# A change to a kernel

A Trainium2 kernel in Tile for eight cores. Each change is traced through the code before it is run; then its result is given, and at the end why.

## The inputs

From the reference program:

~~~python
D_MODEL = 1024
BATCH = 1
SEQ = 512
DEPTH = 2
F32 = jnp.float32
N_MIXERS = 4
N_META = 16
EXPAND = 2
D_INNER = EXPAND * D_MODEL
RMS_EPS = 1e-6
LN_EPS = 1e-5
ROPE_THETA = 10000.0
Q_BLOCK = 128
HY_SHORT = 3
HY_EMB = 33
HY_BANDS = (HY_EMB - 1) // 2
HY_HIDDEN = 64
HY_SHORT_DECAY_PCT = 0.3
HY_LONG_DECAY_PCT = 1.5
HY_DECAY_TARGET = 1e-2
HY_FILTER_EPS = 1e-6
DA_HEAD_DIM = 64
DA_V_DIM = 2 * DA_HEAD_DIM
DA_HEADS = D_INNER // DA_V_DIM
DA_QK = DA_HEADS * 2 * DA_HEAD_DIM
DA_NORM_EPS = 1e-5
GDN_HEAD_DIM = 128
GDN_V_HEADS = D_INNER // GDN_HEAD_DIM
GDN_K_HEADS = GDN_V_HEADS // 2
GDN_QK = GDN_K_HEADS * GDN_HEAD_DIM
GDN_SHORT = 3
GDN_CHUNK = 64
CF_WIDTH = 31
N_A = (DEPTH + 3) // N_MIXERS
N_B = (DEPTH + 2) // N_MIXERS
N_C = (DEPTH + 1) // N_MIXERS
N_D = DEPTH // N_MIXERS
kernel_name = "hybrid_bidir_interleaved_encoder"
~~~

## The kernel

This version passes the check below. Parts that the changes do not touch are left out, as marked.

~~~python
import contextlib
import math
import numpy as np
import ml_dtypes
from concourse import mybir
import concourse.bass as bass
AF = mybir.ActivationFunctionType
OP = mybir.AluOpType
AX = mybir.AxisListType
BF = mybir.dt.bfloat16
F32 = mybir.dt.float32
GROUPS = [list(range(8))]
T = 528
NM = 16
NX = 512
NFFT = 2 * T
NF = T + 1
D = 1024
CH = 256
LAM_INIT = 0.8 - 0.6 * math.exp(-0.3)
# ... lines 21 to 26 left out
def _tables():
    bf = ml_dtypes.bfloat16
    idx = np.arange(NF, dtype=np.int64)
    ang = 2.0 * np.pi * ((idx[:, None] * idx[None, :]) % NFFT) / NFFT
    cs = np.stack([np.cos(ang), np.sin(ang)], axis=1)
    main = np.ascontiguousarray(cs[:512].reshape(4, 128, 2, NF).transpose(1, 0, 2, 3)).astype(bf)
    tail = np.ascontiguousarray(cs[512:]).astype(bf)
    tl = np.linspace(0.0, 1.0, T, dtype=np.float32)[:, None].astype(np.float64)
    w = 2.0 * math.pi * np.arange(T)[:, None] / T
    bands = np.linspace(1e-4, 15.0, 16, dtype=np.float32)[None, :].astype(np.float64)
    z = np.concatenate([tl, np.cos(bands * w), -np.sin(bands * w)], axis=1).T
    z2 = np.concatenate([
        np.concatenate([z[:, 0:256], z[:, 512:528]], axis=1),
        np.concatenate([z[:, 256:512], z[:, 512:528]], axis=1)], axis=0).astype(np.float32)
    mx = math.log(1e-2) / 0.3
    mn = math.log(1e-2) / 1.5
    deltas = np.abs(np.linspace(mn, mx, 2048, dtype=np.float32)).astype(np.float32)[None, :]
    pc = np.zeros((128, 10), np.float32)
    wf = np.full(640, 2.0 / NFFT)
    wf[0] = 1.0 / NFFT
    wf[528] = 1.0 / NFFT
    tpad = np.zeros(640)
    tpad[:T] = tl[:, 0]
    for k in range(5):
        pc[:, k] = -tpad[k * 128:(k + 1) * 128]
        pc[:, 5 + k] = wf[k * 128:(k + 1) * 128]
    order = np.concatenate([np.concatenate([16 + r * 64 + np.arange(64), 2 * r + np.arange(2)]) for r in range(8)])
    inv = 10000.0 ** (-np.arange(0, 64, 2, dtype=np.float64) / 64)
    a = order[None, :] * inv[:, None]
# ... lines 56 to 88 stand in the diff
    with tc.sbuf_pool(name="cst", bufs=1) as cst, tc.psum_pool(name="mm", bufs=3) as pmm, \
            tc.psum_pool(name="sm", bufs=2) as psm:
        def mm_tile(shape, dt=F32):
            return pmm.tile(shape, dt, name="mmt", tag="mmt")
        def sm_tile(shape, dt=F32):
            return psm.tile(shape, dt, name="smt", tag="smt")
        hp = stack.enter_context(tc.sbuf_pool(name="hy", bufs=1))
# ... lines 96 to 104 stand in the diff
        prow = cst.tile([128, 128], BF, name="prow")
        delb = hp.tile([128, CH], F32, name="delb")
# ... lines 107 to 148 stand in the diff
        ssl = bass.ds(spid * CH, CH)
        wsrc = ins["hy_w_in"][0].rearrange("(k p) (s c) -> s p k c", p=128, s=4)
        def load_win(s):
            for hk in range(2):
                SP.dma_start(out=win[:, s, 4 * hk:4 * hk + 4, :], in_=wsrc[s, :, 4 * hk:4 * hk + 4, ssl])
        load_win(2)
        load_win(1)
        for k in range(4):
            SP.dma_start(out=tab[:, k, :, :], in_=d_main[:, k, :, :])
        SP.dma_start(out=tabt[:], in_=d_tail[:])
# ... lines 159 to 161 left out
        SP.dma_start(out=hown[0:64, :], in_=x[0, bass.ds(spid * 64, 64), :])
        SP.dma_start(out=hown[64:66, :], in_=ins["meta"][bass.ds(spid * 2, 2), :])
        wout = cst.tile([128, 2, D], BF, name="wout")
        SP.dma_start(out=wout[:], in_=ins["hy_w_out"][0].rearrange("(k p) n -> p k n", p=128))
        dwin = cst.tile([128, 4, 8, CH], BF, name="dwin")
        dsrc = ins["da_w_in"][0].rearrange("(k p) (s c) -> s p k c", p=128, s=4)
        for s in range(4):
            for hk in range(2):
                SP.dma_start(out=dwin[:, s, 4 * hk:4 * hk + 4, :], in_=dsrc[s, :, 4 * hk:4 * hk + 4, ssl])
        rope = cst.tile([128, 2080], BF, name="rope")
        SP.dma_start(out=rope[:], in_=d_rope[:])
        dwout = cst.tile([128, 2, D], BF, name="dwout")
# ... lines 174 to 187 stand in the diff
        V.tensor_copy(out=par[:], in_=prp[:])
        def col(r):
# ... lines 190 to 195 stand in the diff
        V.tensor_copy(out=w23f[:], in_=w23b[:])
        fsc = hp.tile([128, 4], F32, name="fsc")
        V.tensor_scalar_mul(fsc[:, 3:4], col(R_FR), 1.0 / (2.0 * math.pi))
        for i in range(3):
            V.tensor_tensor(fsc[:, i:i + 1], fsc[:, 3:4], col(R_B1 + i), OP.mult)
        hd_prev = None
        hdn3 = hp.tile([128, 272], BF, name="hdn3")
# ... lines 203 to 209 stand in the diff
            k_ = hp.tile([128, 272], F32, name=f"fk{i}")
            V.tensor_scalar(a_[:], ps[:], fsc[:, 3:4], fsc[:, i:i + 1], OP.mult, OP.add)
            V.tensor_scalar(k_[:], a_[:], MAGIC, MAGIC, OP.add, OP.subtract)
# ... lines 213 to 247 stand in the diff
        hcol = [(0, 0), (0, 128), (1, 0), (1, 128), (0, 256)]
        for k in range(5):
            n = 128 if k < 4 else NM
            h, c0 = hcol[k]
            ps = sm_tile([128, 2, CH])
            PE.matmul(ps[:n].rearrange("p a b -> p (a b)"), lhsT=hdn3[64 * h:64 * h + 64, c0:c0 + n],
                      rhs=w4[64 * h:64 * h + 64].rearrange("p a b -> p (a b)"), start=True, stop=True)
# ... lines 255 to 275 left out
        def proj(w, s, h, dst):
            for hf in range(2):
                for k in range(8):
                    PE.matmul(dst[:, hf, 0:264], lhsT=w[:, s, k, h * 128:(h + 1) * 128],
                              rhs=yT[:, k, hf * 264:(hf + 1) * 264], start=(k == 0), stop=(k == 7))
        ub = {}
        st = {}
        def stream(s, h, eng):
            ps = mm_tile([128, 2, 512])
            proj(win, s, h, ps)
            u = hp.tile([128, 530], BF, name=f"u{s}{h}")
# ... lines 287 to 296 stand in the diff
        vx = [None, None]
        vxs = [None, None]
        vxT = hp.tile([128, 5, CH], BF, name="vxT")
        vps = None
        for h in range(2):
            stream(2, h, V)
# ... lines 303 to 327 left out
        for f in range(5):
# ... lines 329 to 339 left out
            V.tensor_tensor(pa[:m], vs[:m], Hs[:m, f, 0, :].unsqueeze(1).broadcast_to([m, 2, CH]), OP.mult)
            V.tensor_tensor(pb[:m], vs[:m], Hs[:m, f, 1, :].unsqueeze(1).broadcast_to([m, 2, CH]), OP.mult)
            V.tensor_tensor(Y[:m, f, 0], pa[:m, 0], pb[:m, 1], OP.subtract)
            V.tensor_tensor(Y[:m, f, 1], pa[:m, 1], pb[:m, 0], OP.add)
        gate = [None, None]
        for h in range(2):
            stream(0, h, V)
# ... lines 347 to 353 stand in the diff
        yg = cst.tile([128, 2, 8, 66], BF, name="yg")
        for h in range(2):
            ps = mm_tile([128, 2, 512])
            for hf in range(2):
                i = 0
                for f in range(5):
# ... lines 360 to 364 left out
            cv = hp.tile([128, T], BF, name=f"cv{h}")
            V.scalar_tensor_tensor(cv[:].rearrange("p (a b) -> p a b", a=2), ps[:, :, 0:264], rn[:, h:h + 1],
                                   vxs[h][:].rearrange("p (a b) -> p a b", a=2), OP.mult, OP.add)
            V.tensor_tensor(yg[:, h, :, 0:64], cv[:, NM:T].rearrange("p (r t) -> p r t", r=8),
                            gate[h][:, NM:T].rearrange("p (r t) -> p r t", r=8), OP.mult)
            V.tensor_tensor(yg[:, h, :, 64:66], cv[:, 0:NM].rearrange("p (r t) -> p r t", r=8),
# ... lines 371 to 376 stand in the diff
            PE.transpose(pshT[:, k, :], hown[:, k * 128:(k + 1) * 128], ident[:66, :66])
        V.tensor_copy(out=hT[:], in_=pshT[:])
        g1 = dp.tile([128, 8, 66], BF, name="g1")
# ... lines 380 to 386 stand in the diff
                j = 4 * q + jj
                ps = mm_tile([128, 2, 512])
                for hf in range(2):
                    for h in range(2):
                        PE.matmul(ps[:, hf, 0:264], lhsT=wout[:, h, j * 128:(j + 1) * 128],
# ... lines 392 to 501 stand in the diff
            A.activation(raw[:].rearrange("p (a b) -> p a b", a=2), ps[:, :, 0:264], AF.Copy)
            pv = sm_tile([128, 5, 128], BF)
            for k in range(5):
                n = 128 if k < 4 else NM
                PE.transpose(pv[:n, k, :], raw[:, k * 128:k * 128 + n], ident)
# ... lines 507 to 598 stand in the diff
~~~

## The check

Each version is built for the chip and then run in the instruction-level simulator with its race detector on. The run must end, and the outputs must be finite and agree with the reference within bounds. A version can fail by a data race, a semaphore race, a deadlock, NaN or inf, wrong values, a read of memory that it has not written, or a refusal by the build. The simulator fills memory that was never written with NaN and refuses most reads of bytes that still belong to an earlier tile. Tile gives a tile its slot at its first write; tiles of one tag take their slots in the order in which the code first writes them, while other ready work may be reordered; a deadlock over slots is found when the kernel is built.

## Change 1, to the kernel above

~~~diff
--- before.py
+++ after.py
@@ -56,33 +56,52 @@
     c, s = np.cos(a), np.sin(a)
     cosk = np.concatenate([c, c, c, c], axis=0)
     sink = np.concatenate([-s, s, -s, s], axis=0)
-    xcols = np.concatenate([r * 66 + np.arange(64) for r in range(8)])
+    xcols = np.concatenate([r * 66 + b * 16 + np.arange(16) for b in range(4) for r in range(8)])
     cosq, sinq = cosk[:, xcols] * 0.125, sink[:, xcols] * 0.125
     rope = np.concatenate([cosk, sink, cosq, sinq], axis=1).astype(bf)
     ident = np.eye(128)
     perm = np.zeros((128, 128))
     for p in range(128):
         perm[p ^ 32, p] = 1.0
-    fold = np.zeros((128, 128))
+    pi = np.arange(128)
+    fold = (pi[:, None] % 32 == pi[None, :] % 32).astype(np.float32)
+    sel = np.zeros((128, 2, 32))
     for p in range(128):
-        fold[p, p % 64] = 1.0
-        fold[p, p % 64 + 64] = 1.0
-    mats = np.concatenate([ident, perm, np.ones((128, 128))], axis=1).astype(bf)
-    return main, tail, z2, deltas, pc, rope, mats, fold.astype(np.float32)
+        for b in range(2):
+            sel[p, b, b * 16 + p % 16] = 1.0
+    mats = np.concatenate([ident, perm, np.ones((128, 128)), sel.reshape(128, 64)], axis=1).astype(bf)
+    cf = np.zeros((128, 10 + 128 + 272), np.float32)
+    cf[:, 0:10] = pc
+    cf[:, 10:138] = fold
+    cf[:66, 138:] = z2
+    return main, tail, deltas, cf, rope, mats
 def kernel(tc, ins, outs):
     nc = tc.nc
     V, A, P, PE, SP = nc.vector, nc.scalar, nc.gpsimd, nc.tensor, nc.sync
     out = outs[0]
     ins = {k: v[tuple(slice(None) for _ in v.shape)] for k, v in ins.items()}
-    main_np, tail_np, z2_np, del_np, pc_np, rope_np, mats_np, fold_np = _tables()
+    main_np, tail_np, del_np, cf_np, rope_np, mats_np = _tables()
     d_main = nc.inline_tensor(main_np, name="c_dft")
     d_tail = nc.inline_tensor(tail_np, name="c_dftt")
-    d_z2 = nc.inline_tensor(z2_np, name="c_z2")
     d_del = nc.inline_tensor(del_np, name="c_del")
-    d_pc = nc.inline_tensor(pc_np, name="c_pc")
+    d_cf = nc.inline_tensor(cf_np, name="c_cf")
     d_rope = nc.inline_tensor(rope_np, name="c_rope")
     d_mats = nc.inline_tensor(mats_np, name="c_mats")
-    d_fold = nc.inline_tensor(fold_np, name="c_fold")
+    phase = {"pre": None, "acts": []}
+    def nosync(frm, to, why):
+        tc.add_manual_dep(frm, to.name, mybir.DependencyInfo(mybir.DependencyClass.NoSync, mybir.DependencyReason.SCHED_ONLY), reason=why)
+    def table(name):
+        pre = A.preload_act_table_set(name).ins
+        if phase["pre"] is not None:
+            nosync(pre, phase["pre"], "table order")
+        for i in phase["acts"]:
+            nosync(pre, i, "table order")
+        phase["pre"], phase["acts"] = pre, []
+    def tact(*args, **kw):
+        i = A.activation(*args, **kw).ins
+        nosync(i, phase["pre"], "table order")
+        phase["acts"].append(i)
+        return i
     spid = SP.partition_id()
     apid = A.partition_id()
     stack = contextlib.ExitStack()
@@ -96,9 +115,8 @@
         x = ins["x"]
         xt = hp.tile([128, 4, D], BF, name="xt")
         xm = hp.tile([NM, D], BF, name="xm")
-        mats = cst.tile([128, 384], BF, name="mats")
-        pc = cst.tile([128, 10], F32, name="pc")
-        z2 = hp.tile([66, 272], F32, name="z2")
+        mats = cst.tile([128, 448], BF, name="mats")
+        cf = cst.tile([128, 410], F32, name="cf")
         w1b = hp.tile([66, 128], BF, name="w1b")
         w23b = hp.tile([128, 2, 128], BF, name="w23b")
         w4 = hp.tile([128, 2, CH], BF, name="w4")
@@ -107,42 +125,40 @@
         V.memset(w1b[:], 0.0)
         V.memset(w23b[:], 0.0)
         V.memset(prow[:], 0.0)
+        R_B1, R_FR, R_NPRE, R_NPOST, R_SUB = 0, 3, 4, 20, 36
+        R_BIN, R_CW, R_CB, R_SK = 40, 48, 66, 72
         SP.dma_start(out=xm[:], in_=ins["meta"])
         for a in range(4):
             SP.dma_start(out=xt[:, a, :], in_=x[0, a * 128:(a + 1) * 128, :])
-        A.dma_start(out=z2[:], in_=d_z2[:])
+        bsl = bass.ds(apid * CH, CH)
+        A.dma_start(out=mats[:], in_=d_mats[:])
+        bsh = [bass.ds(apid * CH + 128 * h, 128) for h in range(2)]
         for h in range(2):
-            A.dma_start(out=w1b[33 * h:33 * h + 33, 64 * h:64 * h + 64], in_=ins["hy_f_w1"][0])
-        R_B1, R_B2, R_B3, R_FR, R_NPRE, R_NPOST, R_SUB = 0, 1, 2, 3, 4, 20, 36
-        R_BIN, R_CW, R_CB, R_SK = 40, 48, 66, 72
-        for r, nme in ((R_B1, "hy_f_b1"), (R_B2, "hy_f_b2"), (R_B3, "hy_f_b3"), (R_FR, "hy_f_freq")):
-            for h in range(2):
-                A.dma_start(out=prow[r:r + 1, 64 * h:64 * h + 64], in_=ins[nme])
-        A.dma_start(out=pc[:], in_=d_pc[:])
-        A.dma_start(out=prow[R_NPRE:R_NPRE + 16, :], in_=ins["norm_pre"].rearrange("l (k p) -> (l k) p", p=128))
-        A.dma_start(out=mats[:], in_=d_mats[:])
-        for h in range(2):
-            A.dma_start(out=w23b[64 * h:64 * h + 64, 0, 64 * h:64 * h + 64], in_=ins["hy_f_w2"][0])
-            A.dma_start(out=w23b[64 * h:64 * h + 64, 1, 64 * h:64 * h + 64], in_=ins["hy_f_w3"][0])
-        A.dma_start(out=prow[R_NPOST:R_NPOST + 16, :], in_=ins["norm_post"].rearrange("l (k p) -> (l k) p", p=128))
-        A.dma_start(out=prow[R_SUB:R_SUB + 1, :], in_=ins["da_subln"])
-        bsl = bass.ds(apid * CH, CH)
-        for s in range(4):
-            A.dma_start(out=prow[R_BIN + 2 * s:R_BIN + 2 * s + 2, :],
-                        in_=ins["hy_b_in"].rearrange("o (s c) -> (o s) c", s=4)[s, bsl].rearrange("(h p) -> h p", p=128))
-        for j in range(3):
-            for s in range(3):
-                r = R_CW + 6 * j + 2 * s
-                A.dma_start(out=prow[r:r + 2, :],
-                            in_=ins["hy_conv_w"].rearrange("o j (s c) -> (o j) s c", s=3)[j, s, bsl].rearrange("(h p) -> h p", p=128))
-        for s in range(3):
-            A.dma_start(out=prow[R_CB + 2 * s:R_CB + 2 * s + 2, :],
-                        in_=ins["hy_conv_b"].rearrange("o (s c) -> (o s) c", s=3)[s, bsl].rearrange("(h p) -> h p", p=128))
+            A.dma_start(out=prow[R_BIN + 4 * h:R_BIN + 4 * h + 4, :],
+                        in_=ins["hy_b_in"].rearrange("o (s c) -> (o s) c", s=4)[:, bsh[h]])
+            A.dma_start(out=prow[R_CW + 9 * h:R_CW + 9 * h + 9, :],
+                        in_=ins["hy_conv_w"][0].rearrange("j (s c) -> (j s) c", s=3)[:, bsh[h]])
+            A.dma_start(out=prow[R_CB + 3 * h:R_CB + 3 * h + 3, :],
+                        in_=ins["hy_conv_b"].rearrange("o (s c) -> (o s) c", s=3)[:, bsh[h]])
         A.dma_start(out=prow[R_SK:R_SK + 2, :], in_=ins["hy_skip"][0, bsl].rearrange("(h p) -> h p", p=128))
         A.dma_start(out=delb[:], in_=d_del[0:1, bsl].broadcast_to([128, CH]))
         for h in range(2):
             A.dma_start(out=w4[64 * h:64 * h + 64, :, :],
                         in_=ins["hy_f_w4"][0].rearrange("k (d c) -> k d c", d=2)[:, :, bsl])
+        for r, nme in ((0, "hy_f_b1"), (1, "hy_f_b2"), (2, "hy_f_b3"), (3, "hy_f_freq")):
+            P.dma_start(out=prow[r:r + 1, :].rearrange("r (h k) -> r h k", h=2), in_=ins[nme].unsqueeze(1).broadcast_to([1, 2, 64]))
+        P.dma_start(out=prow[R_NPRE:R_NPRE + 16, :], in_=ins["norm_pre"].rearrange("l (k p) -> (l k) p", p=128))
+        P.dma_start(out=prow[R_NPOST:R_NPOST + 16, :], in_=ins["norm_post"].rearrange("l (k p) -> (l k) p", p=128))
+        P.dma_start(out=prow[R_SUB:R_SUB + 1, :], in_=ins["da_subln"])
+        P.dma_start(out=cf[:], in_=d_cf[:])
+        for h in range(2):
+            P.dma_start(out=w1b[33 * h:33 * h + 33, 64 * h:64 * h + 64], in_=ins["hy_f_w1"][0])
+        for h in range(2):
+            P.dma_start(out=w23b[64 * h:64 * h + 64, 0, 64 * h:64 * h + 64], in_=ins["hy_f_w2"][0])
+            P.dma_start(out=w23b[64 * h:64 * h + 64, 1, 64 * h:64 * h + 64], in_=ins["hy_f_w3"][0])
+        pc = cf[:, 0:10]
+        fold = cf[:, 10:138]
+        z2 = cf[0:66, 138:410]
         win = hp.tile([128, 4, 8, CH], BF, name="win")
         tab = hp.tile([128, 4, 2, NF], BF, name="tab")
         tabt = hp.tile([17, 2, NF], BF, name="tabt")
@@ -174,14 +190,14 @@
         SP.dma_start(out=dwout[:], in_=ins["da_w_out"][0].rearrange("(k p) n -> p k n", p=128))
         lamb = cst.tile([128, 4, 64], BF, name="lamb")
         SP.dma_start(out=lamb[:], in_=ins["da_lambda"].rearrange("o a b -> o (a b)").broadcast_to([128, 256]).rearrange("p (a b) -> p a b", a=4))
-        gpf = cst.tile([128, 512], BF, name="gpf")
-        for h in range(2):
-            SP.dma_start(out=gpf[64 * h:64 * h + 64, :], in_=ins["norm_post"][1:2, 512 * h:512 * h + 512].broadcast_to([64, 512]))
-        fold = cst.tile([128, 128], F32, name="fold")
-        SP.dma_start(out=fold[:], in_=d_fold[:])
+        gpf = cst.tile([128, 256], BF, name="gpf")
+        for g in range(4):
+            SP.dma_start(out=gpf[32 * g:32 * g + 32, :], in_=ins["norm_post"][1:2, 256 * g:256 * g + 256].broadcast_to([32, 256]))
         ident = mats[:, 0:128]
         perm = mats[:, 128:256]
         ones = mats[:, 256:384]
+        sel = mats[:, 384:448].rearrange("p (b t) -> p b t", b=2)
+        table("natural_log_exp_and_others")
         prp = sm_tile([128, 128], BF)
         PE.transpose(prp[:], prow[:], ident)
         par = cst.tile([128, 128], F32, name="par")
@@ -190,6 +206,39 @@
             return par[:, r:r + 1]
         eps6 = cst.tile([128, 1], F32, name="eps6")
         V.memset(eps6[:], 1e-6)
+        gfull = hp.tile([128, 8, 128], BF, name="gfull")
+        P.tensor_copy(out=gfull[:], in_=par[:, R_NPRE:R_NPRE + 8].unsqueeze(2).broadcast_to([128, 8, 128]))
+        yT = hp.tile([128, 8, T], BF, name="yT")
+        sst = hp.tile([128, 5], F32, name="sst")
+        rst = hp.tile([128, 5], F32, name="rst")
+        V.memset(sst[:], 1.0)
+        junk = hp.tile([128, D], BF, name="junk")
+        junk2 = hp.tile([128, D], BF, name="junk2")
+        xn = hp.tile([128, 5, D], BF, name="xn")
+        for grp in ((0, 1, 2), (3, 4)):
+            for a in grp:
+                n = NM if a == 0 else 128
+                src = xm[:] if a == 0 else xt[:, a - 1, :]
+                if a % 2 == 0:
+                    A.activation(junk[:n], src, AF.Square, accum_out=sst[:n, a:a + 1])
+                else:
+                    V.scalar_tensor_tensor(junk2[:n], src, 1.0, src, OP.mult, OP.mult, accum_out=sst[:n, a:a + 1])
+            gs = slice(grp[0], grp[-1] + 1)
+            tact(rst[:, gs], sst[:, gs], AF.Ln, bias=eps6[:], scale=1.0 / D)
+            tact(rst[:, gs], rst[:, gs], AF.Exp, scale=-0.5)
+            for a in grp:
+                n = NM if a == 0 else 128
+                src = xm[:] if a == 0 else xt[:, a - 1, :]
+                V.tensor_scalar(xn[:n, a, :], src, rst[:n, a:a + 1], None, OP.mult)
+                ps = sm_tile([128, 8, 128], BF)
+                for k in range(8):
+                    PE.transpose(ps[:, k, 0:n], xn[:n, a, k * 128:(k + 1) * 128], ident[:n, :n])
+                c0 = 0 if a == 0 else NM + (a - 1) * 128
+                V.tensor_tensor(yT[:, :, c0:c0 + n], ps[:, :, 0:n], gfull[:, :, 0:n], OP.mult)
+        decay = hp.tile([128, 5, CH], F32, name="decay")
+        for k in range(5):
+            tact(decay[:, k, :], delb[:], AF.Exp, scale=pc[:, k:k + 1])
+        table("silu_and_others")
         w1f = hp.tile([66, 128], F32, name="w1f")
         w23f = hp.tile([128, 2, 128], F32, name="w23f")
         V.tensor_copy(out=w1f[:], in_=w1b[:])
@@ -203,7 +252,7 @@
         for i in range(3):
             ps = sm_tile([128, 272])
             if i == 0:
-                PE.matmul(ps[:], lhsT=w1f[:], rhs=z2[:], start=True, stop=True)
+                PE.matmul(ps[:], lhsT=w1f[:], rhs=z2, start=True, stop=True)
             else:
                 PE.matmul(ps[:], lhsT=w23f[:, i - 1, :], rhs=hd_prev[:], start=True, stop=True)
             a_ = hp.tile([128, 272], F32, name=f"fa{i}")
@@ -213,35 +262,9 @@
             V.tensor_tensor(a_[:], a_[:], k_[:], OP.subtract)
             if i < 2:
                 hd_prev = hp.tile([128, 272], F32, name=f"fh{i}")
-                A.activation(hd_prev[:], a_[:], AF.Sin, scale=2.0 * math.pi * (1.0 - 2.0 ** -21))
+                tact(hd_prev[:], a_[:], AF.Sin, scale=2.0 * math.pi * (1.0 - 2.0 ** -21))
             else:
-                A.activation(hdn3[:], a_[:], AF.Sin, scale=2.0 * math.pi * (1.0 - 2.0 ** -21))
-        gfull = hp.tile([128, 8, 128], BF, name="gfull")
-        P.tensor_copy(out=gfull[:], in_=par[:, R_NPRE:R_NPRE + 8].unsqueeze(2).broadcast_to([128, 8, 128]))
-        yT = hp.tile([128, 8, T], BF, name="yT")
-        sst = hp.tile([128, 5], F32, name="sst")
-        rst = hp.tile([128, 5], F32, name="rst")
-        junk = hp.tile([128, D], BF, name="junk")
-        junk2 = hp.tile([128, D], BF, name="junk2")
-        xn = hp.tile([128, 5, D], BF, name="xn")
-        for a in (4, 0, 1, 2, 3):
-            n = NM if a == 4 else 128
-            src = xm[:] if a == 4 else xt[:, a, :]
-            if a in (0, 2, 4):
-                A.activation(junk[:n], src, AF.Square, accum_out=sst[:n, a:a + 1])
-            else:
-                V.scalar_tensor_tensor(junk2[:n], src, 1.0, src, OP.mult, OP.mult, accum_out=sst[:n, a:a + 1])
-            A.activation(rst[:n, a:a + 1], sst[:n, a:a + 1], AF.Ln, bias=eps6[:n], scale=1.0 / D)
-            A.activation(rst[:n, a:a + 1], rst[:n, a:a + 1], AF.Exp, scale=-0.5)
-            V.tensor_scalar(xn[:n, a, :], src, rst[:n, a:a + 1], None, OP.mult)
-            ps = sm_tile([128, 8, 128], BF)
-            for k in range(8):
-                PE.transpose(ps[:, k, 0:n], xn[:n, a, k * 128:(k + 1) * 128], ident[:n, :n])
-            c0 = 0 if a == 4 else NM + a * 128
-            V.tensor_tensor(yT[:, :, c0:c0 + n], ps[:, :, 0:n], gfull[:, :, 0:n], OP.mult)
-        decay = hp.tile([128, 5, CH], F32, name="decay")
-        for k in range(5):
-            A.activation(decay[:, k, :], delb[:], AF.Exp, scale=pc[:, k:k + 1])
+                tact(hdn3[:], a_[:], AF.Sin, scale=2.0 * math.pi * (1.0 - 2.0 ** -21))
         filt = hp.tile([128, 5, 2, CH], BF, name="filt")
         fab = hp.tile([128, 5, 2, CH], BF, name="fab")
         hsd = hp.tile([128, 5, 2, CH], BF, name="hsd")
@@ -287,10 +310,10 @@
             P.memset(u[:, 0:1], 0.0)
             P.memset(u[:, 529:530], 0.0)
             A.activation(u[:, 1:529].rearrange("p (a b) -> p a b", a=2), ps[:, :, 0:264], AF.Identity,
-                         bias=col(R_BIN + 2 * s + h))
+                         bias=col(R_BIN + 4 * h + s))
             c = hp.tile([128, T], BF, name=f"c{s}{h}")
-            w = [col(R_CW + 6 * j + 2 * s + h) for j in range(3)]
-            V.tensor_scalar(c[:], u[:, 1:529], w[1], col(R_CB + 2 * s + h), OP.mult, OP.add)
+            w = [col(R_CW + 9 * h + 3 * j + s) for j in range(3)]
+            V.tensor_scalar(c[:], u[:, 1:529], w[1], col(R_CB + 3 * h + s), OP.mult, OP.add)
             V.scalar_tensor_tensor(c[:], u[:, 0:528], w[0], c[:], OP.mult, OP.add)
             V.scalar_tensor_tensor(c[:], u[:, 2:530], w[2], c[:], OP.mult, OP.add)
             st[s, h] = c
@@ -347,7 +370,7 @@
             ps = mm_tile([128, 2, 512])
             proj(win, 3, h, ps)
             sz = hp.tile([128, T], BF, name=f"sz{h}")
-            A.activation(sz[:].rearrange("p (a b) -> p a b", a=2), ps[:, :, 0:264], AF.Silu, bias=col(R_BIN + 6 + h))
+            tact(sz[:].rearrange("p (a b) -> p a b", a=2), ps[:, :, 0:264], AF.Silu, bias=col(R_BIN + 4 * h + 3))
             g_ = hp.tile([128, T], BF, name=f"g{h}")
             V.tensor_tensor(g_[:], sz[:], st[0, h][:], OP.mult)
             gate[h] = g_
@@ -371,6 +394,7 @@
                             gate[h][:, 0:NM].rearrange("p (r t) -> p r t", r=8), OP.mult)
         stack.close()
         dp = stack.enter_context(tc.sbuf_pool(name="da", bufs=1, reuse_waits="tile"))
+        table("natural_log_exp_and_others")
         hT = dp.tile([128, 8, 66], BF, name="hT")
         pshT = sm_tile([128, 8, 66], BF)
         for k in range(8):
@@ -380,7 +404,30 @@
         P.tensor_copy(out=g1[:], in_=par[:, R_NPOST:R_NPOST + 8].unsqueeze(2).broadcast_to([128, 8, 66]))
         g2 = dp.tile([128, 8, 66], BF, name="g2")
         P.tensor_copy(out=g2[:], in_=par[:, R_NPRE + 8:R_NPRE + 16].unsqueeze(2).broadcast_to([128, 8, 66]))
-        ym = dp.tile([128, 8, 66], F32, name="ym")
+        hsq = dp.tile([128, 8, 66], BF, name="hsq")
+        A.activation(hsq[:], hT[:], AF.Square)
+        hg2 = dp.tile([128, 8, 66], BF, name="hg2")
+        V.tensor_tensor(hg2[:], hT[:], g2[:], OP.mult)
+        psv = sm_tile([128, 66])
+        for k in range(8):
+            PE.matmul(psv[:], lhsT=ones, rhs=hsq[:, k, :], start=(k == 0), stop=(k == 7))
+        shh = dp.tile([128, 66], F32, name="shh")
+        V.tensor_scalar(shh[:], psv[:], 1.0 / D, 1e-6, OP.mult, OP.add)
+        lt = dp.tile([128, 2, 64], F32, name="lt")
+        V.tensor_tensor(lt[:], lamb[:].rearrange("p (a b) d -> p a b d", b=2)[:, :, 0, :],
+                        lamb[:].rearrange("p (a b) d -> p a b d", b=2)[:, :, 1, :], OP.mult)
+        l2 = dp.tile([128, 2], F32, name="l2")
+        V.tensor_reduce(l2[:], lt[:], AX.X, OP.add)
+        tact(l2[:], l2[:], AF.Exp)
+        nlam = dp.tile([128, 1], F32, name="nlam")
+        V.tensor_tensor(nlam[:], l2[:, 1:2], l2[:, 0:1], OP.subtract)
+        V.tensor_scalar_add(nlam[:], nlam[:], -LAM_INIT)
+        slv = dp.tile([128, 1], F32, name="slv")
+        V.tensor_scalar_mul(slv[:], col(R_SUB), 1.0 - LAM_INIT)
+        av = dp.tile([128, 8, 66], BF, name="av")
+        ag2 = dp.tile([128, 8, 66], BF, name="ag2")
+        prd = dp.tile([128, 3, 8, 66], BF, name="prd")
+        rins = []
         for q in range(2):
             pout = dp.tile([128, 8, 4, 66], BF, name=f"po{q}")
             for jj in range(4):
@@ -392,110 +439,118 @@
                                   rhs=yg[:, h, 4 * hf:4 * hf + 4, :], start=(h == 0), stop=(h == 1))
                 src = ps[:, :, 0:264].rearrange("p a (r t) -> p a r t", r=4)
                 dst = pout[:, :, jj, :].rearrange("p (a r) t -> p a r t", a=2)
-                for hf in range(2):
-                    if hf == 0:
-                        A.activation(dst[:, hf], src[:, hf], AF.Copy)
-                    else:
-                        V.tensor_copy(out=dst[:, hf], in_=src[:, hf])
+                A.activation(dst[:, 0], src[:, 0], AF.Copy)
+                V.tensor_copy(out=dst[:, 1], in_=src[:, 1])
             rin = dp.tile([128, 8, 264], BF, name=f"ri{q}")
             with tc.collective(replica_groups=GROUPS, shared_outs=[rin[:]], sems=1) as cc:
                 (recv,) = cc.sems
                 inc = cc.remote_dma_broadcast_einops(rin[:], pout[:].rearrange("p s j t -> p s (j t)"), remote_sem=recv,
                                                      rearrange="R p S f -> S p R f")
                 cc.wait_inc(recv, inc, acquire=[rin[:]])
-            r4 = dp.tile([128, 4, 264], BF, name=f"r4{q}")
-            r2 = dp.tile([128, 2, 264], BF, name=f"r2{q}")
-            V.tensor_tensor(r4[:], rin[:, 0:4], rin[:, 4:8], OP.add)
-            V.tensor_tensor(r2[:], r4[:, 0:2], r4[:, 2:4], OP.add)
-            V.tensor_tensor(ym[:, 4 * q:4 * q + 4, :].rearrange("p j t -> p (j t)"), r2[:, 0], r2[:, 1], OP.add)
-        def token_rs(src, nm):
-            sq = dp.tile([128, 8, 66], BF, name="sq" + nm)
-            A.activation(sq[:], src, AF.Square)
-            ps = sm_tile([128, 66])
+            rins.append(rin)
+        pst = sm_tile([128, 3, 66])
+        for q in range(2):
+            jq = slice(4 * q, 4 * q + 4)
+            ps = mm_tile([128, 2, 512])
+            yv = ps[:, 0, 0:264].rearrange("p (j t) -> p j t", j=4)
+            for r in range(8):
+                PE.matmul(ps[:, 0, 0:264], lhsT=ident, rhs=rins[q][:, r, :], start=(r == 0), stop=(r == 7))
+            V.tensor_tensor(av[:, jq], yv, g1[:, jq], OP.mult)
+            A.activation(prd[:, 0, jq], yv, AF.Square)
+            V.tensor_tensor(prd[:, 1, jq], av[:, jq], hT[:, jq], OP.mult)
+            A.activation(prd[:, 2, jq], av[:, jq], AF.Square)
+            V.tensor_tensor(ag2[:, jq], av[:, jq], g2[:, jq], OP.mult)
+            for j in range(4 * q, 4 * q + 4):
+                PE.matmul(pst[:], lhsT=ones, rhs=prd[:, :, j, :], start=(j == 0), stop=(j == 7))
+        rs1 = dp.tile([128, 66], F32, name="rs1")
+        rs2 = dp.tile([128, 66], F32, name="rs2")
+        rc = dp.tile([128, 66], F32, name="rc")
+        t1 = dp.tile([128, 66], F32, name="mt1")
+        tact(rs1[:], pst[:, 0, :], AF.Ln, bias=eps6[:], scale=1.0 / D)
+        tact(rs1[:], rs1[:], AF.Exp, scale=-0.5)
+        V.tensor_tensor(t1[:], rs1[:], pst[:, 2, :], OP.mult)
+        V.scalar_tensor_tensor(t1[:], pst[:, 1, :], 2.0, t1[:], OP.mult, OP.add)
+        V.tensor_tensor(t1[:], t1[:], rs1[:], OP.mult)
+        V.scalar_tensor_tensor(t1[:], t1[:], 1.0 / D, shh[:], OP.mult, OP.add)
+        tact(rs2[:], t1[:], AF.Ln)
+        tact(rs2[:], rs2[:], AF.Exp, scale=-0.5)
+        V.tensor_tensor(rc[:], rs1[:], rs2[:], OP.mult)
+        y2 = dp.tile([128, 8, 66], BF, name="y2")
+        y2b = dp.tile([128, 8, 66], BF, name="y2b")
+        evs = []
+        for q in range(2):
+            jq = slice(4 * q, 4 * q + 4)
+            V.tensor_tensor(y2b[:, jq], hg2[:, jq], rs2[:].unsqueeze(1).broadcast_to([128, 4, 66]), OP.mult)
+            V.tensor_tensor(y2[:, jq], ag2[:, jq], rc[:].unsqueeze(1).broadcast_to([128, 4, 66]), OP.mult)
+            V.tensor_tensor(y2[:, jq], y2[:, jq], y2b[:, jq], OP.add)
+            y2q = y2[:, jq].rearrange("p k t -> p (k t)")
+            ev = dp.tile([128, 8, 4, 66], BF, name=f"ev{q}")
+            with tc.collective(replica_groups=GROUPS, shared_outs=[ev[:]], sems=1) as cc:
+                (recv,) = cc.sems
+                inc = cc.remote_dma_broadcast_einops(ev[:].rearrange("p r k t -> p r (k t)"), y2q,
+                                                     remote_sem=recv, repeat="R p f -> S p R f")
+                cc.wait_inc(recv, inc, acquire=[ev[:]])
+            evs.append(ev)
+        h1b = dp.tile([128, 8, 66], BF, name="h1b")
+        V.tensor_tensor(h1b[:], av[:], rs1[:].unsqueeze(1).broadcast_to([128, 8, 66]), OP.mult)
+        V.tensor_tensor(h1b[:], h1b[:], hT[:], OP.add)
+        psh = sm_tile([128, 2, 256], BF)
+        for u in range(2):
             for k in range(8):
-                PE.matmul(ps[:], lhsT=ones, rhs=sq[:, k, :], start=(k == 0), stop=(k == 7))
-            r_ = dp.tile([128, 66], F32, name="rs" + nm)
-            A.activation(r_[:], ps[:], AF.Ln, bias=eps6[:], scale=1.0 / D)
-            A.activation(r_[:], r_[:], AF.Exp, scale=-0.5)
-            return r_
-        rs1 = token_rs(ym[:], "a")
-        yg1 = dp.tile([128, 8, 66], F32, name="yg1")
-        V.tensor_tensor(yg1[:], ym[:], g1[:], OP.mult)
-        V.tensor_tensor(yg1[:], yg1[:], rs1[:].unsqueeze(1).broadcast_to([128, 8, 66]), OP.mult)
-        h1 = dp.tile([128, 8, 66], F32, name="h1")
-        V.tensor_tensor(h1[:], yg1[:], hT[:], OP.add)
-        rs2 = token_rs(h1[:], "b")
-        hg = dp.tile([128, 8, 66], F32, name="hg")
-        V.tensor_tensor(hg[:], h1[:], g2[:], OP.mult)
-        y2 = dp.tile([128, 8, 66], BF, name="y2")
-        V.tensor_tensor(y2[:], hg[:], rs2[:].unsqueeze(1).broadcast_to([128, 8, 66]), OP.mult)
-        ev = dp.tile([128, 8, 8, 66], BF, name="ev")
-        with tc.collective(replica_groups=GROUPS, shared_outs=[ev[:]], sems=1) as cc:
-            (recv,) = cc.sems
-            inc = cc.remote_dma_broadcast_einops(ev[:].rearrange("p r k t -> p r (k t)"), y2[:].rearrange("p k t -> p (k t)"),
-                                                 remote_sem=recv, repeat="R p f -> S p R f")
-            cc.wait_inc(recv, inc, acquire=[ev[:]])
-        h1b = dp.tile([128, 8, 66], BF, name="h1b")
-        P.tensor_copy(out=h1b[:], in_=h1[:])
-        psh = sm_tile([128, 4, 128], BF)
-        for k in range(8):
-            dh = k // 4
-            PE.transpose(psh[64 * dh:64 * dh + 64, k % 4, :], h1b[:, k, 0:64], ident)
-        h1t = dp.tile([128, 512], BF, name="h1t")
-        A.activation(h1t[:], psh[:].rearrange("p a b -> p (a b)"), AF.Copy)
-        lt = dp.tile([128, 2, 64], F32, name="lt")
-        V.tensor_tensor(lt[:], lamb[:].rearrange("p (a b) d -> p a b d", b=2)[:, :, 0, :],
-                        lamb[:].rearrange("p (a b) d -> p a b d", b=2)[:, :, 1, :], OP.mult)
-        l2 = dp.tile([128, 2], F32, name="l2")
-        V.tensor_reduce(l2[:], lt[:], AX.X, OP.add)
-        A.activation(l2[:], l2[:], AF.Exp)
-        nlam = dp.tile([128, 1], F32, name="nlam")
-        V.tensor_tensor(nlam[:], l2[:, 1:2], l2[:, 0:1], OP.subtract)
-        V.tensor_scalar_add(nlam[:], nlam[:], -LAM_INIT)
-        slv = dp.tile([128, 1], F32, name="slv")
-        V.tensor_scalar_mul(slv[:], col(R_SUB), 1.0 - LAM_INIT)
+                g = k // 2
+                PE.transpose(psh[32 * g:32 * g + 32, u, (k % 2) * 128:(k % 2) * 128 + 128], h1b[:, k, 32 * u:32 * u + 32], ident)
+        h1t = dp.tile([128, 2, 256], BF, name="h1t")
+        V.tensor_copy(out=h1t[:], in_=psh[:])
+        table("silu_and_others")
         qT = dp.tile([128, 2, NX], BF, name="qT")
         kT = dp.tile([128, 2, T], BF, name="kT")
         vN = dp.tile([128, 2, 5, 128], BF, name="vN")
         szq = dp.tile([128, 2, NX], BF, name="szq")
         def projx(s, h, dst):
             for k in range(8):
-                PE.matmul(dst, lhsT=dwin[:, s, k, h * 128:(h + 1) * 128], rhs=ev[:, :, k, 0:64],
+                PE.matmul(dst, lhsT=dwin[:, s, k, h * 128:(h + 1) * 128], rhs=evs[k // 4][:, :, k % 4, 0:64],
                           start=(k == 0), stop=(k == 7))
         def proja(s, h, dst):
             for hf in range(2):
                 for k in range(8):
                     PE.matmul(dst[:, hf, 0:264], lhsT=dwin[:, s, k, h * 128:(h + 1) * 128],
-                              rhs=ev[:, 4 * hf:4 * hf + 4, k, :], start=(k == 0), stop=(k == 7))
+                              rhs=evs[k // 4][:, 4 * hf:4 * hf + 4, k % 4, :], start=(k == 0), stop=(k == 7))
         def rope_apply(raw, n, cos, sin, dst, nm):
             t1 = dp.tile([128, n], BF, name="t1" + nm)
             t2 = dp.tile([128, n], BF, name="t2" + nm)
-            V.tensor_tensor(t1[:], raw[:], cos, OP.mult)
-            nb = [(0, min(n, 512))] + ([(512, n)] if n > 512 else [])
-            ps = mm_tile([128, 2, 512], F32)
-            flat = ps[:].rearrange("p a b -> p (a b)")
-            for lo, hi in nb:
-                PE.matmul(flat[:, lo:hi], lhsT=perm, rhs=raw[:, lo:hi], start=True, stop=True)
-            V.tensor_tensor(t2[:], flat[:, 0:n], sin, OP.mult)
-            V.tensor_tensor(dst, t1[:], t2[:], OP.add)
-        for h in range(2):
+            P.tensor_tensor(t1[:], raw[:], cos, OP.mult)
+            ps = mm_tile([128, 2, 512])
+            hn = n // 2
+            for i in range(2):
+                PE.matmul(ps[:, i, 0:hn], lhsT=perm, rhs=raw[:, i * hn:i * hn + hn], start=True, stop=True)
+            V.tensor_tensor(t2[:].rearrange("p (a b) -> p a b", a=2), ps[:, :, 0:hn], sin.rearrange("p (a b) -> p a b", a=2), OP.mult)
+            if dst.shape[1] == n:
+                V.tensor_tensor(dst, t1[:], t2[:], OP.add)
+            else:
+                raise ValueError
+        def perm_view(ap):
+            return ap.rearrange("p (b r t) -> p r b t", b=4, r=8)
+        def nat_view(ap):
+            return ap.rearrange("p (r b t) -> p r b t", b=4, r=8)
+        def do_k(h):
             ps = mm_tile([128, 2, 512])
             proja(1, h, ps)
             raw = dp.tile([128, T], BF, name=f"kr{h}")
             A.activation(raw[:].rearrange("p (a b) -> p a b", a=2), ps[:, :, 0:264], AF.Copy)
             rope_apply(raw, T, rope[:, 0:528], rope[:, 528:1056], kT[:, h, :], f"k{h}")
+        def do_q(h):
             ps = mm_tile([128, 2, 512])
             projx(0, h, ps[:, 0, :])
             raw = dp.tile([128, NX], BF, name=f"qr{h}")
-            A.activation(raw[:], ps[:, 0, :], AF.Copy)
+            A.activation(perm_view(raw[:]), nat_view(ps[:, 0, :]), AF.Copy)
             rope_apply(raw, NX, rope[:, 1056:1568], rope[:, 1568:2080], qT[:, h, :], f"q{h}")
-        for h in range(2):
+        def do_z(h):
             ps = mm_tile([128, 2, 512])
             projx(3, h, ps[:, 0, :])
             sg = dp.tile([128, NX], BF, name=f"sg{h}")
-            A.activation(sg[:], ps[:, 0, :], AF.Silu)
+            tact(perm_view(sg[:]), nat_view(ps[:, 0, :]), AF.Silu)
             V.tensor_scalar(szq[:, h, :], sg[:], slv[:], None, OP.mult)
-        for h in range(2):
+        def do_v(h):
             ps = mm_tile([128, 2, 512])
             proja(2, h, ps)
             raw = dp.tile([128, T], BF, name=f"vr{h}")
@@ -507,92 +562,114 @@
             V.tensor_copy(out=vN[:, h, 0:4, :], in_=pv[:, 0:4, :])
             V.tensor_copy(out=vN[:NM, h, 4, :], in_=pv[:NM, 4, :])
         oT = dp.tile([128, 2, NX], BF, name="oT")
-        with tc.sbuf_pool(name="att", bufs=3) as att:
-            for qi in range(4):
+        att = stack.enter_context(tc.sbuf_pool(name="att", bufs=3))
+        units = {}
+        def scores(qi, h):
+            nm_ = att.tile([128, 2], F32, name="nm")
+            sm_ = att.tile([128, 2], F32, name="sums")
+            pr = [None, None]
+            scs = [mm_tile([128, 1024]) for _ in range(2)]
+            for lo, hi in ((0, 512), (512, 528)):
+                for m in range(2):
+                    PE.matmul(scs[m][:, lo:hi], lhsT=qT[64 * m:64 * m + 64, h, qi * 128:(qi + 1) * 128],
+                              rhs=kT[64 * m:64 * m + 64, h, lo:hi], start=True, stop=True)
+            for m in range(2):
+                V.tensor_reduce(nm_[:, m:m + 1], scs[m][:, 0:T], AX.X, OP.max, negate=True)
+                pr[m] = att.tile([128, T], BF, name=f"pr{m}")
+                tact(pr[m][:], scs[m][:, 0:T], AF.Exp, bias=nm_[:, m:m + 1], accum_out=sm_[:, m:m + 1])
+            cc_ = att.tile([128, 1], F32, name="cc")
+            V.reciprocal(cc_[:], sm_[:, 1:2])
+            V.scalar_tensor_tensor(cc_[:], cc_[:], nlam[:], sm_[:, 0:1], OP.mult, OP.mult)
+            cb = att.tile([128, T], BF, name="cb")
+            V.scalar_tensor_tensor(cb[:], pr[1][:], cc_[:], pr[0][:], OP.mult, OP.add)
+            units[qi, h] = (sm_, cb)
+        def values(qi, h):
+            sm_, cb = units[qi, h]
+            pt = sm_tile([128, 5, 128], BF)
+            for k in range(5):
+                n = 128 if k < 4 else NM
+                PE.transpose(pt[:n, k, :], cb[:, k * 128:k * 128 + n], ident)
+            pts = att.tile([128, 5, 128], BF, name="pts")
+            A.activation(pts[:, 0:4, :], pt[:, 0:4, :], AF.Copy)
+            V.tensor_copy(out=pts[:NM, 4, :], in_=pt[:NM, 4, :])
+            po = sm_tile([128, 128])
+            for k in range(5):
+                n = 128 if k < 4 else NM
+                PE.matmul(po[:], lhsT=pts[:n, k, :], rhs=vN[:n, h, k, :], start=(k == 0), stop=(k == 4))
+            ss = att.tile([128, 1], F32, name="ss")
+            jk = att.tile([128, 128], BF, name="jk")
+            A.activation(jk[:], po[:], AF.Square, accum_out=ss[:])
+            e_ = att.tile([128, 1], F32, name="e_")
+            V.scalar_tensor_tensor(e_[:], sm_[:, 0:1], 1e-5, sm_[:, 0:1], OP.mult, OP.mult)
+            V.scalar_tensor_tensor(e_[:], ss[:], 1.0 / 128.0, e_[:], OP.mult, OP.add)
+            tact(e_[:], e_[:], AF.Ln)
+            tact(e_[:], e_[:], AF.Exp, scale=-0.5)
+            on = att.tile([128, 128], BF, name="on")
+            V.tensor_scalar(on[:], po[:], e_[:], None, OP.mult)
+            pot = sm_tile([128, 128], BF)
+            PE.transpose(pot[:], on[:], ident)
+            V.tensor_tensor(oT[:, h, qi * 128:(qi + 1) * 128], pot[:], szq[:, h, qi * 128:(qi + 1) * 128], OP.mult)
+        fos = [dp.tile([128, 2, D], BF, name=f"fo{u}") for u in range(2)]
+        def outproj(qi):
+            u, b = qi // 2, qi % 2
+            ps = mm_tile([128, 2, 512])
+            for dh in range(2):
                 for h in range(2):
-                    nm_ = att.tile([128, 2], F32, name="nm")
-                    sm_ = att.tile([128, 2], F32, name="sums")
-                    pr = [None, None]
-                    scs = [mm_tile([128, 1024]) for _ in range(2)]
-                    for lo, hi in ((0, 512), (512, 528)):
-                        for m in range(2):
-                            PE.matmul(scs[m][:, lo:hi], lhsT=qT[64 * m:64 * m + 64, h, qi * 128:(qi + 1) * 128],
-                                      rhs=kT[64 * m:64 * m + 64, h, lo:hi], start=True, stop=True)
-                    for m in range(2):
-                        V.tensor_reduce(nm_[:, m:m + 1], scs[m][:, 0:T], AX.X, OP.max, negate=True)
-                        pr[m] = att.tile([128, T], BF, name=f"pr{m}")
-                        A.activation(pr[m][:], scs[m][:, 0:T], AF.Exp, bias=nm_[:, m:m + 1], accum_out=sm_[:, m:m + 1])
-                    cc_ = att.tile([128, 1], F32, name="cc")
-                    V.reciprocal(cc_[:], sm_[:, 1:2])
-                    V.scalar_tensor_tensor(cc_[:], cc_[:], nlam[:], sm_[:, 0:1], OP.mult, OP.mult)
-                    cb = att.tile([128, T], BF, name="cb")
-                    V.scalar_tensor_tensor(cb[:], pr[1][:], cc_[:], pr[0][:], OP.mult, OP.add)
-                    pt = sm_tile([128, 5, 128], BF)
-                    for k in range(5):
-                        n = 128 if k < 4 else NM
-                        PE.transpose(pt[:n, k, :], cb[:, k * 128:k * 128 + n], ident)
-                    pts = att.tile([128, 5, 128], BF, name="pts")
-                    A.activation(pts[:, 0:4, :], pt[:, 0:4, :], AF.Copy)
-                    V.tensor_copy(out=pts[:NM, 4, :], in_=pt[:NM, 4, :])
-                    po = sm_tile([128, 128])
-                    for k in range(5):
-                        n = 128 if k < 4 else NM
-                        PE.matmul(po[:], lhsT=pts[:n, k, :], rhs=vN[:n, h, k, :], start=(k == 0), stop=(k == 4))
-                    ss = att.tile([128, 1], F32, name="ss")
-                    jk = att.tile([128, 128], BF, name="jk")
-                    A.activation(jk[:], po[:], AF.Square, accum_out=ss[:])
-                    e_ = att.tile([128, 1], F32, name="e_")
-                    V.scalar_tensor_tensor(e_[:], sm_[:, 0:1], 1e-5, sm_[:, 0:1], OP.mult, OP.mult)
-                    V.scalar_tensor_tensor(e_[:], ss[:], 1.0 / 128.0, e_[:], OP.mult, OP.add)
-                    A.activation(e_[:], e_[:], AF.Ln)
-                    A.activation(e_[:], e_[:], AF.Exp, scale=-0.5)
-                    on = att.tile([128, 128], BF, name="on")
-                    V.tensor_scalar(on[:], po[:], e_[:], None, OP.mult)
-                    pot = sm_tile([128, 128], BF)
-                    PE.transpose(pot[:], on[:], ident)
-                    V.tensor_tensor(oT[:, h, qi * 128:(qi + 1) * 128], pot[:], szq[:, h, qi * 128:(qi + 1) * 128], OP.mult)
-        fo = dp.tile([128, 8, 512], BF, name="fo")
-        for s in range(8):
-            ps = mm_tile([128, 2, 512])
-            for h in range(2):
-                for dh in range(2):
-                    PE.matmul(ps[64 * dh:64 * dh + 64, 0, :], lhsT=oT[:, h, s * 64:(s + 1) * 64],
-                              rhs=dwout[:, h, dh * 512:(dh + 1) * 512], start=(h == 0), stop=(h == 1),
-                              tile_position=(0, 64 * dh), skip_group_check=True)
-            if s % 2 == 0:
-                A.activation(fo[:, s, :], ps[:, 0, :], AF.Copy)
-            else:
-                V.tensor_copy(out=fo[:, s, :], in_=ps[:, 0, :])
-        fi = dp.tile([128, 8, 512], BF, name="fi")
-        with tc.collective(replica_groups=GROUPS, shared_outs=[fi[:]], sems=1) as cc:
-            (recv,) = cc.sems
-            inc = cc.remote_dma_broadcast_einops(fi[:], fo[:], remote_sem=recv, rearrange="R p S f -> S p R f")
-            cc.wait_inc(recv, inc, acquire=[fi[:]])
-        r4 = dp.tile([128, 4, 512], BF, name="fr4")
-        r2 = dp.tile([128, 2, 512], BF, name="fr2")
-        yf = dp.tile([128, 512], F32, name="yf")
-        V.tensor_tensor(r4[:], fi[:, 0:4], fi[:, 4:8], OP.add)
-        V.tensor_tensor(r2[:], r4[:, 0:2], r4[:, 2:4], OP.add)
-        V.tensor_tensor(yf[:], r2[:, 0], r2[:, 1], OP.add)
-        fss = dp.tile([128, 1], F32, name="fss")
-        fjk = dp.tile([128, 512], BF, name="fjk")
-        A.activation(fjk[:], yf[:], AF.Square, accum_out=fss[:])
-        psf = sm_tile([128, 1])
-        PE.matmul(psf[:], lhsT=fold[:], rhs=fss[:], start=True, stop=True)
-        fr = dp.tile([128, 1], F32, name="fr")
-        A.activation(fr[:], psf[:], AF.Ln, bias=eps6[:], scale=1.0 / D)
-        A.activation(fr[:], fr[:], AF.Exp, scale=-0.5)
-        yfg = dp.tile([128, 512], F32, name="yfg")
-        V.tensor_tensor(yfg[:], yf[:], gpf[:], OP.mult)
-        fin = dp.tile([128, 512], BF, name="fin")
-        V.scalar_tensor_tensor(fin[:], yfg[:], fr[:], h1t[:], OP.mult, OP.add)
-        fa = dp.tile([128, 8, 512], BF, name="fall")
-        with tc.collective(replica_groups=GROUPS, shared_outs=[fa[:]], sems=1) as cc:
-            (recv,) = cc.sems
-            inc = cc.remote_dma_broadcast_einops(fa[:], fin[:], remote_sem=recv, repeat="R p f -> S p R f")
-            cc.wait_inc(recv, inc, acquire=[fa[:]])
-        for dh in range(2):
-            (SP if dh == 0 else A).dma_start(
-                out=out[0, :, dh * 512:(dh + 1) * 512].rearrange("(r t) f -> t r f", r=8),
-                in_=fa[64 * dh:64 * dh + 64])
+                    PE.matmul(ps[:, dh, :], lhsT=oT[:, h, qi * 128:(qi + 1) * 128],
+                              rhs=dwout[:, h, dh * 512:(dh + 1) * 512], start=(h == 0), stop=(h == 1))
+            A.activation(fos[u][:, b, 0:512], ps[:, 0, :], AF.Copy)
+            V.tensor_copy(out=fos[u][:, b, 512:1024], in_=ps[:, 1, :])
+        def finish(u):
+            fi = dp.tile([128, 2, D], BF, name=f"fi{u}")
+            with tc.collective(replica_groups=GROUPS, shared_outs=[fi[:]], sems=1) as cc:
+                (recv,) = cc.sems
+                inc = cc.remote_dma_broadcast_einops(fi[:].rearrange("p b d -> p (b d)"), fos[u][:].rearrange("p b d -> p (b d)"),
+                                                     remote_sem=recv, rearrange="R (S t) f -> S (R t) f")
+                cc.wait_inc(recv, inc, acquire=[fi[:]])
+            ps = sm_tile([128, 256])
+            for g in range(4):
+                for b in range(2):
+                    PE.matmul(ps[32 * g:32 * g + 32, :], lhsT=sel[:, b, :], rhs=fi[:, b, g * 256:(g + 1) * 256],
+                              start=(b == 0), stop=(b == 1), tile_position=(0, 32 * g), skip_group_check=True)
+            fss = dp.tile([128, 1], F32, name=f"fss{u}")
+            fjk = dp.tile([128, 256], BF, name=f"fjk{u}")
+            A.activation(fjk[:], ps[:], AF.Square, accum_out=fss[:])
+            yfg = dp.tile([128, 256], F32, name=f"yfg{u}")
+            V.tensor_tensor(yfg[:], ps[:], gpf[:], OP.mult)
+            psf = sm_tile([128, 1])
+            PE.matmul(psf[:], lhsT=fold, rhs=fss[:], start=True, stop=True)
+            fr = dp.tile([128, 1], F32, name=f"fr{u}")
+            tact(fr[:], psf[:], AF.Ln, bias=eps6[:], scale=1.0 / D)
+            tact(fr[:], fr[:], AF.Exp, scale=-0.5)
+            fin = dp.tile([128, 256], BF, name=f"fin{u}")
+            V.scalar_tensor_tensor(fin[:], yfg[:], fr[:], h1t[:, u, :], OP.mult, OP.add)
+            fa = dp.tile([128, 8, 256], BF, name=f"fa{u}")
+            with tc.collective(replica_groups=GROUPS, shared_outs=[fa[:]], sems=1) as cc:
+                (recv,) = cc.sems
+                inc = cc.remote_dma_broadcast_einops(fa[:], fin[:], remote_sem=recv, repeat="R p f -> S p R f")
+                cc.wait_inc(recv, inc, acquire=[fa[:]])
+            for g in range(4):
+                (SP if g % 2 == 0 else A).dma_start(
+                    out=out[0].rearrange("(r u t) d -> u t r d", r=8, u=2)[u, :, :, 256 * g:256 * g + 256],
+                    in_=fa[32 * g:32 * g + 32])
+        do_z(0)
+        do_z(1)
+        table("natural_log_exp_and_others")
+        do_k(0)
+        do_q(0)
+        scores(0, 0)
+        do_k(1)
+        do_q(1)
+        scores(0, 1)
+        do_v(0)
+        do_v(1)
+        order = [(q, h) for q in range(4) for h in range(2)]
+        for i, (q, h) in enumerate(order):
+            if i + 2 < 8:
+                scores(*order[i + 2])
+            values(q, h)
+            if h == 1:
+                outproj(q)
+                if q % 2 == 1:
+                    finish(q // 2)
         stack.close()
~~~

### Trace

1. The hunks, in order.
 - Tables: `xcols` permuted by 16-token blocks, `fold` is modulo 32, new `sel`, and `pc`, `fold`, `z2` packed into `cf` [128,410].
 - `nosync`, `table` and `tact` are new scheduling helpers.
 - Loads: `prow` rows are renumbered and part of the DMAs moves to the GpSimd queue.
 - `gpf` becomes [128,256] with four 32-row groups.
 - RMS section moves up, with meta as index 0 and grouped Ln/Exp.
 - `stream` and the gate use new `col` indices.
 - Layer 1 norms: `rin` is summed on PE, with statistics in `pst`. The gather is split into `ev0` and `ev1`.
 - `psh` and `h1t` use four quadrants. Attention is pipelined through `scores`, `values`, `outproj` and `finish`, with a split exchange.

2. Parameter rows. `R_BIN + 4*h` with h=0,1 covers rows 40..47. `R_CW + 9*h` covers 48..65, `R_CB + 3*h` covers 66..71, and the skip takes 72,73. There is no overlap. The conv source "j (s c) -> (j s) c" puts tap j, stream s at row 3j+s, and the reader is `col(R_CW + 9 * h + 3 * j + s)`. The bias reader `R_BIN + 4 * h + s` and the gate reader `R_BIN + 4 * h + 3` agree. The b1, b2, b3 and freq rows 0..3 match `R_B1 + i` and `R_FR`. The two-copy source [1,2,64] fills 128 columns. Rows not loaded hold zero from `V.memset(prow[:], 0.0)`, so the transpose reads no NaN.

3. `cf`. Columns 0:10 are pc, 10:138 fold and 138:410 z2, 272 wide on 66 rows. All are fp32, as before. One DMA writes all of `cf` before any view is read.

4. RMS. Could `tact(rst[:, gs], sst[:, gs], ...)` read unwritten rows? Meta (a=0) writes only 16 rows of column 0, but `V.memset(sst[:], 1.0)` fills all five columns first. Ln(1/1024+1e-6) is finite. Groups are 0:3 and 3:5. At a=0 c0=0 and n=16; at a=1 c0=16; at a=4 c0=400, ending at 528. `yT` is covered. The old code used `accum_out` on an unset `sst`, and it passed, so the output overwrites rather than adds; the memset does not corrupt it.

5. Table edges. Each `table` makes the new preload follow the earlier preload and its recorded activations; each `tact` follows its preload. All edges point backwards in code order: Ln/Exp and decay Exp, then Sin and Silu, then Exp/Ln, then the z Silu, then Exp/Ln. No data edge goes from a later phase to an earlier one, so no cycle exists. Whether Sin belongs to `silu_and_others`, and whether the builder repairs a mismatch, the printed code does not show; the Trainium skill's ScalarE page says the back end puts a load before an activation that needs one.

6. Layer 1 sum. For each q, eight identity matmuls add `rins[q][:, r, :]` into one bank, N=264, start at r=0 and stop at r=7. `prd` holds y², av·h and av². `pst[:]` is 198 fp32 columns, 792 bytes, opened at j=0 and closed at j=7 across both q. Does another `first_mm` fall in its bank? The inner sums use an mm tile, so another bank. `psv` was already read by `shh`, and the next sm tile is `psh`; `pst` holds its own slot until its last read.
 The formula: t1 = (rs1·S2 + 2·S1)·rs1/D + shh, which is the mean square of h + rs1·av plus 1e-6. y2 = hg2·rs2 + ag2·rs1·rs2. This equals h1·g2·rs2. Each Vector operation takes at most one PSUM tensor.

7. Gather. `ev{q}` is [128,8,4,66]; the reader takes `evs[k // 4][:, :, k % 4, 0:64]`. k=0 is ev0 slot 0, k=5 is ev1 slot 1 and k=7 is ev1 slot 3. These match `jq`. N is 512 for projx and 264 per half for proja.

8. Permutation. q, z and the q rope must agree. Activation writes "p (b r t) -> p r b t" from "p (r b t) -> p r b t", so column b·128+r·16+t holds token r·64+b·16+t. `xcols` runs b outer, r inner, t last: the same order. K, V and their rope stay natural. `rope_apply` splits 528 as 264+264 and 512 as 256+256, one bank each. `t1` on GpSimd has only SBUF operands.

9. `psh`. For k=7, u=1: g=3, rows 96..127, columns 128..255, source `h1b[:, 7, 32:64]`. Output is 32 rows by 128. Is start 96 a legal column tile? The Trainium skill's TensorE page lists 0/32/64/96. The bf16 runs are even and aligned, so every element lands at its address. All 128×2×256 elements are written. Row 32g+t, feature 256g+(k%2)·128+p is consistent with `gpf`.

10. Attention buffers. "sums" and "cb" have three slots. Trip i=0 writes unit 2 while units 0 and 1 live: three. Trip i=1 writes unit 3 into the slot of unit 0, whose last readers are in `values` of trip 0, earlier in code. Trip i=5 writes unit 7; i=6 and 7 write none. Slots suffice. PSUM: mm is 3×2 banks and sm is 2×1, eight in all. `scores` takes two mm slots, both freed by its own Exp. In `values`, `pt` frees after the `pts` copies, then `po` and `pot` take two. In `finish`, `ps` and `psf` take two. No tile waits on a later one.

11. `finish`. After `outproj(qi)`, row r·16+t of `fos[u][:, b]` is token r·64+(2u+b)·16+t. The exchange "R (S t) f -> S (R t) f" gives receiver S rows R·16+t. `sel` maps row p to b·16+p%16, summing over R, so the result row is local token 32u+b·16+t, the same as `h1t[:, u]`. Each g writes its own quadrant, so start=True at b=0 clears only that quadrant. `fold` sums the four quadrants for one token. The final store "(r u t) d -> u t r d" has t=32, shape [32,8,256], equal to `fa[32g:32g+32]`. For u=0 and u=1 the DRAM rows are disjoint. The 16-partition exchange form depends on the collective helper, which is not printed.

12. Pools. `att` now stays open while `dp.tile` is called; `cst.tile` is likewise called after `hp` opens. Closing runs att, then dp. New dp tiles are some 100 KiB at most beside about 35 KiB in cst, far from 208 KiB. Names in `dp` are distinct: `fa0` in `hp` is another pool.

13. Weighing. No certain fault was found. The riskiest new access is the partition-splitting exchange into `fi`, closed on values by the `sel` mapping; next come the 32-row transposes at row 96 and the set membership of Sin. The forecast is a pass, with a build refusal as the main residual.

Verdict before the run: it passes the check (chance of passing: 77 in 100).

### Result

The version passed the check.

## Why change 1 passed

A near version read memory that it had not written, or went out of bounds:

~~~text
concourse.bass_interp.WorkerFailure: Worker process crashed during simulation: 1 (exit code 1), 2 (exit code 1), 3 (exit code 1), 4 (exit code 1), 5 (exit code 1), 6 (exit code 1), 7 (exit code 1), 8 (exit code 1)
Worker 1 raised ValueError: prow_117: access pattern [[256, 4], [1, 256]] at element offset 5120, with 2-byte elements, spans bytes [0, 512) of each partition, counted from the tensor's first byte there, but the tensor's bytes there are [0, 256). On trn2 a run past the end does not wrap into the next partition: it lands on whatever is allocated after the tensor in the same one. Keep the access inside the tensor, or allocate one tensor that covers the whole range
[cut]
~~~

From that version to this one (the hunks that bear on the fault; 2 others are left out):

~~~diff
--- before.py
+++ after.py
@@ -133,11 +133,12 @@
         bsl = bass.ds(apid * CH, CH)
         A.dma_start(out=mats[:], in_=d_mats[:])
-        A.dma_start(out=prow[R_BIN:R_BIN + 8, :].rearrange("(s h) p -> s h p", s=4),
-                    in_=ins["hy_b_in"].rearrange("o (s c) -> (o s) c", s=4)[:, bsl].rearrange("s (h p) -> s h p", p=128))
-        for j in range(3):
-            A.dma_start(out=prow[R_CW + 6 * j:R_CW + 6 * j + 6, :].rearrange("(s h) p -> s h p", s=3),
-                        in_=ins["hy_conv_w"][0, j].rearrange("(s c) -> s c", s=3)[:, bsl].rearrange("s (h p) -> s h p", p=128))
-        A.dma_start(out=prow[R_CB:R_CB + 6, :].rearrange("(s h) p -> s h p", s=3),
-                    in_=ins["hy_conv_b"].rearrange("o (s c) -> (o s) c", s=3)[:, bsl].rearrange("s (h p) -> s h p", p=128))
+        bsh = [bass.ds(apid * CH + 128 * h, 128) for h in range(2)]
+        for h in range(2):
+            A.dma_start(out=prow[R_BIN + 4 * h:R_BIN + 4 * h + 4, :],
+                        in_=ins["hy_b_in"].rearrange("o (s c) -> (o s) c", s=4)[:, bsh[h]])
+            A.dma_start(out=prow[R_CW + 9 * h:R_CW + 9 * h + 9, :],
+                        in_=ins["hy_conv_w"][0].rearrange("j (s c) -> (j s) c", s=3)[:, bsh[h]])
+            A.dma_start(out=prow[R_CB + 3 * h:R_CB + 3 * h + 3, :],
+                        in_=ins["hy_conv_b"].rearrange("o (s c) -> (o s) c", s=3)[:, bsh[h]])
         A.dma_start(out=prow[R_SK:R_SK + 2, :], in_=ins["hy_skip"][0, bsl].rearrange("(h p) -> h p", p=128))
         A.dma_start(out=delb[:], in_=d_del[0:1, bsl].broadcast_to([128, CH]))
@@ -310,8 +311,8 @@
             P.memset(u[:, 529:530], 0.0)
             A.activation(u[:, 1:529].rearrange("p (a b) -> p a b", a=2), ps[:, :, 0:264], AF.Identity,
-                         bias=col(R_BIN + 2 * s + h))
+                         bias=col(R_BIN + 4 * h + s))
             c = hp.tile([128, T], BF, name=f"c{s}{h}")
-            w = [col(R_CW + 6 * j + 2 * s + h) for j in range(3)]
-            V.tensor_scalar(c[:], u[:, 1:529], w[1], col(R_CB + 2 * s + h), OP.mult, OP.add)
+            w = [col(R_CW + 9 * h + 3 * j + s) for j in range(3)]
+            V.tensor_scalar(c[:], u[:, 1:529], w[1], col(R_CB + 3 * h + s), OP.mult, OP.add)
             V.scalar_tensor_tensor(c[:], u[:, 0:528], w[0], c[:], OP.mult, OP.add)
             V.scalar_tensor_tensor(c[:], u[:, 2:530], w[2], c[:], OP.mult, OP.add)
@@ -370,5 +371,5 @@
             proj(win, 3, h, ps)
             sz = hp.tile([128, T], BF, name=f"sz{h}")
-            tact(sz[:].rearrange("p (a b) -> p a b", a=2), ps[:, :, 0:264], AF.Silu, bias=col(R_BIN + 6 + h))
+            tact(sz[:].rearrange("p (a b) -> p a b", a=2), ps[:, :, 0:264], AF.Silu, bias=col(R_BIN + 4 * h + 3))
             g_ = hp.tile([128, T], BF, name=f"g{h}")
             V.tensor_tensor(g_[:], sz[:], st[0, h][:], OP.mult)
~~~

The pass could most easily have broken at the parameter loads into `prow`, a [128,128] bf16 tile with 256 bytes per partition.

The near version viewed `prow[R_BIN:R_BIN + 8, :]` as "(s h) p -> s h p". Its inner `h` steps one whole row. The two rows merge into a run of 256 elements, which the message prints as [[256, 4], [1, 256]] at offset 5120 (40 × 128). That spans 512 bytes where the partition holds 256. The simulator refused it, naming only this load. The conv weight and bias loads had the same form (not run).

The rule is in the message and on the skill's DMA page: partitions come from dim 0 alone, and a later step runs on inside the same partition.

The passing version loads once per `h`. `prow[R_BIN + 4 * h:R_BIN + 4 * h + 4, :]` is four plain rows of 128, fed by `bsh[h]`, which starts at `apid * CH + 128 * h`. Dim 0 alone now steps partitions.

The order became h-major, so the readers had to change too: `col(R_BIN + 4 * h + s)`, `col(R_CW + 9 * h + 3 * j + s)`, `col(R_CB + 3 * h + s)` and, for the gate, `R_BIN + 4 * h + 3`. Rows 40..47, 48..65 and 66..71 are each filled and read consistently.

The trace in hindsight. The forecast was right. Step 2 decided it: its row map 40..47, 48..65, 66..71, then 72 and 73, recounts correctly and shows that the h-major loads and their readers agree. It did not ask which dimension of the destination steps partitions, the point where the near version failed; step 13 named the exchange into `fi` as the riskiest access instead.

The 792 bytes of `pst`, the eight PSUM banks, and some 100 KiB for `dp` beside about 35 KiB for `cst` hold on recount.

Step 11 rested on the unprinted collective helper and step 5 on unprinted table membership; the pass settles both for this check, not for a chip.

To carry over. When small DMAs into SBUF rows are merged into one, check that only dim 0 of the SBUF view steps partitions; where rows are reordered to achieve that, recompute every reader's index.
